# A change to a kernel

A Trainium2 kernel in raw Bass. Each change is traced through the code before it is run; then its result is given, and at the end why.

## The inputs

From the reference program:

~~~python
D_MODEL = 1024
BATCH = 1
SEQ = 512
DEPTH = 4
DEC_BATCH = 8
DEC_SEQ = 8
PAST_LEN = 1024
PAGE_SIZE = 128
N_MIXERS = 3
N_GMLP_LAYERS = (DEPTH + 2) // 3
N_CONV_LAYERS = (DEPTH + 1) // 3
N_MLA_LAYERS = DEPTH // 3
ALPHA = (2.0 * DEPTH) ** 0.25
BETA = (8.0 * DEPTH) ** -0.25
LN_EPS = 1e-5
RMS_EPS = 1e-6
GMLP_DIM = 2 * D_MODEL
GMLP_GROUPS = 8
GMLP_CHUNK = 128
CONV_WIDTH = 31
MLA_HEADS = 8
MLA_Q_RANK = 384
MLA_KV_RANK = 256
MLA_NOPE = 128
MLA_ROPE = 64
MLA_V = 128
ROPE_THETA = 10000.0
Q_BLOCK = 128
MLA_SCALE = (MLA_NOPE + MLA_ROPE) ** -0.5
FFN_DIM = ((8 * D_MODEL + 3 * 256 - 1) // (3 * 256)) * 256
kernel_name = 'hybrid_gmlp_conformer_mla_adaln_deepnorm_step'
~~~

The reference program's inputs, by name, type and shape:

~~~text
x_prompt: float32 [1, 512, 1024]
x_sample: float32 [8, 8, 1024]
cache_ckv: float32 [1, 80, 128, 256]
cache_krope: float32 [1, 80, 128, 64]
state_conv: float32 [1, 8, 30, 1024]
page_table: int32 [8, 8]
c_prompt: float32 [1, 1024]
c_sample: float32 [8, 1024]
ada_w: float32 [4, 1024, 6144]
ada_b: float32 [4, 6144]
ln_mix_g: float32 [4, 1024]
ln_mix_b: float32 [4, 1024]
ln_ffn_g: float32 [4, 1024]
ln_ffn_b: float32 [4, 1024]
ffn_w_gate: float32 [4, 1024, 2816]
ffn_w_up: float32 [4, 1024, 2816]
ffn_w_down: float32 [4, 2816, 1024]
gmlp_w_in: float32 [2, 1024, 4096]
gmlp_ln_g: float32 [2, 2048]
gmlp_ln_b: float32 [2, 2048]
gmlp_w_s: float32 [2, 8, 128, 128]
gmlp_b_s: float32 [2, 8, 128]
gmlp_w_out: float32 [2, 2048, 1024]
conv_w_pw1: float32 [1, 1024, 2048]
conv_b_pw1: float32 [1, 2048]
conv_w_dw: float32 [1, 31, 1024]
conv_b_dw: float32 [1, 1024]
conv_ln_g: float32 [1, 1024]
conv_ln_b: float32 [1, 1024]
conv_w_pw2: float32 [1, 1024, 1024]
conv_b_pw2: float32 [1, 1024]
mla_w_down: float32 [1, 1024, 704]
mla_g_q: float32 [1, 384]
mla_g_kv: float32 [1, 256]
mla_w_uq: float32 [1, 384, 1536]
mla_w_uk: float32 [1, 256, 8, 128]
mla_w_uv: float32 [1, 256, 8, 128]
mla_w_o: float32 [1, 1024, 1024]
~~~

## The kernel

This version passes the check below. Parts that the changes do not touch are left out, as marked.

~~~python
from contextlib import ExitStack
import numpy as np
import concourse.bass as bass
from concourse import mybir
F32 = mybir.dt.float32
F32R = mybir.dt.float32r
I32 = mybir.dt.int32
ACT = mybir.ActivationFunctionType
ALU = mybir.AluOpType
AX = mybir.AxisListType
P = 128
D = 1024
# ... lines 13 to 16 left out
TOK = SEQ + NS
HALF = TOK // 2
# ... lines 19 to 23 left out
FFN = 2816
# ... lines 25 to 40 left out
UNIT = 1024
SLOTS, BANKS = 5, 4
# ... lines 43 to 46 left out
PAIRED_FROM = 3
QK = KT // 2
HALF_UNIT = UNIT // 2
# ... lines 50 to 60 left out
def ada_used_by(l, m):
    return ADA_FIRST + sum(n for t, n in ada_groups(l)[0].items() if t <= m)
# ... lines 63 to 74 left out
class Tally:
    def __init__(self, start=0):
        self.n = start
    def up(self, k=1):
        self.n += k
        return self.n
# ... lines 81 to 89 left out
def half_cols(h):
    return slice(h * HALF, (h + 1) * HALF)
def trunk(nc, A, O):
    ctx = ExitStack()
    with ctx:
        def sem(name):
            return ctx.enter_context(nc.semaphore(name))
# ... lines 97 to 138 left out
        w_raw = at("w_raw", [P, SLOTS, UNIT], F32, top[0] - size([P, SLOTS, UNIT]))
        HB = 2 * KT * TOK * 4
# ... lines 141 to 144 left out
        a_hi = at("a_hi", [P, KT, TOK], F32R, a_at)
        a_lo = at("a_lo", [P, KT, TOK], F32R, a_at + HB // 2)
# ... lines 147 to 158 left out
        pr = lp("pr", [P, 2, HALF])
# ... lines 160 to 177 left out
        s4_hi = at("s4_hi", [P, HALF_UNIT], F32R, s4_at)
        s4_lo = at("s4_lo", [P, HALF_UNIT], F32R, s4_at + 4 * HALF_UNIT)
        s4_raw = at("s4_raw", [P, HALF_UNIT], F32, s4_at + 4 * HALF_UNIT)
        assert s4_at + 8 * HALF_UNIT <= hf_at
# ... lines 182 to 257 left out
        ms = Place(h_at, HB, "mla-h2")
# ... lines 259 to 290 left out
        pb = ctx.enter_context(nc.psum_tensor("pb", [P, 8, 512], F32))
        const_in = sem("const_in")
        const_made = sem("const_made")
        raw_full = [sem(f"raw_full{i}") for i in range(SLOTS)]
# ... lines 295 to 318 left out
        a_ready = sem("a_ready")
# ... lines 320 to 383 left out
        sp_ready = sem("sp_ready")
        sp_turned = sem("sp_turned")
        spt_act = sem("spt_act")
        spt_dve = sem("spt_dve")
        ctx_ready = sem("ctx_ready")
        ctx_turned = sem("ctx_turned")
        ctxs_done = sem("ctxs_done")
        se_ready = sem("se_ready")
        uv_full = sem("uv_full")
        fgb_in = sem("fgb_in")
        yt_ready = sem("yt_ready")
        yt_copied = sem("yt_copied")
        mv_ready = sem("mv_ready")
        sd_ready = sem("sd_ready")
        rs_ready = sem("rs_ready")
        xh_ready = sem("xh_ready")
        y_pool = sem("y_pool")
        y_dve = sem("y_dve")
        y_out = sem("y_out")
        out_done = sem("out_done")
        form_hi = sem("form_hi")
# ... lines 405 to 410 stand in the diff
        t_low = sem("t_low")
        t4_made = sem("t4_made")
        pair_kept = sem("pair_kept")
        pair_gated = sem("pair_gated")
        gated_hi = sem("gated_hi")
        def one(t, m, cols=slice(None)):
            return t[:, m, cols]
        def per_row(t, e, m):
            r = t[:, e % RING_T, m, :]
            return r[:, 0:1], r[:, 1:NC].unsqueeze(2).to_broadcast([P, DEC_B, DEC_T])
        def bt(ap):
            return ap.rearrange("p (b t) -> p b t", b=DEC_B)
        def full_s(ap):
            return ap[:, SAMPLES:].rearrange("p (b t) -> p b t", b=DEC_B)
        def one1(t, m, off):
            return t[:, off + m:off + m + 1]
        def wcols(w, k0, k1, c0, n):
            return w[k0 * P:k1 * P, c0:c0 + n].rearrange("(k p) n -> p k n", p=P)
        def ada_slot(l, p):
            return ada_w1[:, p % ADA1, :]
        def ada_place(p):
# ... lines 432 to 437 left out
        GU = ((0, 6), (6, 8), (14, 8))
        DCH = ((0, 256), (256, 256), (512, 192))
        class Plan:
# ... lines 441 to 446 left out
            def unit(self, *srcs, paired=False):
                u = len(self.srcs)
                self.srcs.append(srcs)
                self.words.append(sum(a.shape[1] * a.shape[2] for a in srcs))
# ... lines 451 to 520 left out
        def plan_conv(l):
            j = l // 3
            for m in range(KT):
                us = [plan.unit(wcols(A["conv_w_pw1"][j], 0, KT, (m + part_ * KT) * P, P)) for part_ in range(2)]
                if m == 0:
                    first = us
                elif m == 1:
                    plan.product(4)
                    for u in first + us:
# ... lines 530 to 556 left out
        def plan_ffn(l):
            wg, wu, wd = A["ffn_w_gate"][l], A["ffn_w_up"][l], A["ffn_w_down"][l]
            for n, (first, count) in enumerate(GU):
                for m in range(first, first + count):
                    if m == 1:
                        continue
                    if m in (PAIRED_FROM, first) and m:
                        plan.sums_begin(l, n)
                    us = [plan.unit(wcols(w, 0, KT, (m + e) * P, P), paired=m >= PAIRED_FROM)
                          for e in range(2 if m == 0 else 1) for w in (wg, wu)]
                    if m >= PAIRED_FROM:
# ... lines 568 to 581 left out
                if n < 2:
                    plan_down_all(wd, first, count)
                    plan.mark[l, "d", n] = len(plan.srcs)
            plan_down_norm(wd, GU[2][0], GU[2][1])
# ... lines 586 to 591 left out
        N_UNITS = len(plan.srcs)
        landed, slot_landed = [], [0] * SLOTS
        for u in range(N_UNITS):
            landed.append(16 * len(plan.srcs[u]) + slot_landed[plan.slot[u]])
            slot_landed[plan.slot[u]] = landed[u]
        block = ctx.enter_context(nc.Block())
        def turns_of(p, by_act):
            return [TURNS * p + i for i in range(TURNS) if (i in ACT_TURNS) == by_act]
        def turn_copied(n):
            by_act = n % TURNS in ACT_TURNS
            done = sum((i % TURNS in ACT_TURNS) == by_act for i in range(n + 1))
            return (turns_act if by_act else turns_dve), done
        def turn_dst(n):
            i = n % TURNS
            if i >= 8:
                return pgrT[:, (i - 8) * 512:(i - 7) * 512]
            return pgT[:, i // 4, i // 2 % 2, i % 2 * 512:(i % 2 + 1) * 512]
        expand_at = []
        turn_at = []
        stat_banks = {}
        tail_banks = {}
        aux_at = {}
# ... lines 614 to 619 stand in the diff
        def tail_rows(tt):
            return P if tt < TT - 1 else NS
        def v_order():
            for blk, tt in first_order(2):
                yield blk * 256, 256, tt, blk if tt == TT - 1 else None
            for b in range(V_BLOCKS):
                for ps, tts in enumerate(V_PASSES):
                    for tt in tts:
                        yield 512 + b * VW, VW, tt, 2 + 2 * b + ps if tt == tts[-1] else None
        def first_order(n_blocks):
            for tts in ((0, 1), (2, 3, 4)):
                for blk in range(2):
                    for tt in tts:
                        yield blk, tt
            for blk in range(2, n_blocks):
                for tt in range(TT):
                    yield blk, tt
        ada_b = A["ada_b"].rearrange("l (m c) -> (l m) c", c=P)
        loads = [
            (ident[:], A["c_ident"]),
            (stage[:, 0, :], ada_b[0:P]),
            (stage[0:DEPTH * ADA_M - P, 1, :], ada_b[P:]),
# ... lines 642 to 650 left out
        def _(sp):
            for dst, src in loads[0::2]:
                sp.dma_start(dst, src).then_inc(const_in, 16)
            U = Tally()
            def load_to(end):
                while U.n < end:
# ... lines 657 to 662 left out
                    for src in plan.srcs[u]:
                        words = src.shape[1] * src.shape[2]
                        sp.dma_start(w_raw[:, s, at_:at_ + words].rearrange("p (k n) -> p k n", k=src.shape[1]), src
                                     ).then_inc(raw_full[s], 16)
                        at_ += words
                    U.up()
            AP = Tally(KT)
# ... lines 670 to 692 left out
            def ffn(l):
                if l + 1 < DEPTH:
# ... lines 695 to 698 left out
                    for n, (first, count) in enumerate(GU):
                        for m in range(first + (first == 0), first + count):
# ... lines 701 to 712 left out
            a_n = Tally()
            for l in range(DEPTH):
                j, t = l // 3, 2 * l
                if l % 3 == 0:
                    for gg in range(2):
                        load_to(plan.mark[l, "v", gg])
                        if l == 0 and gg:
                            ada_to(0, KT + sum(ADA_V[:gg]) + ADA0)
                    for b in range(V_BLOCKS):
                        load_to(plan.mark[l, "v", 2 + b])
                        if l == 0:
                            for q in (2 + 2 * b, 3 + 2 * b):
                                ada_to(0, KT + sum(ADA_V[:q]) + ADA0)
                    sp.wait_ge(h_ready, 4 * t + 4)
                    for ph in range(2):
                        for g in range(4 * ph, 4 * ph + 4):
                            load_to(plan.mark[l, 0, 8] + 4 if g == 4 else plan.mark[l, ph, min(2 * (g % 4) + 3, 8)])
                            sp.wait_ge(a_ready, 8 + a_n.n - 4)
# ... lines 731 to 777 left out
                a_n.up(2 * FFN // P)
# ... lines 779 to 803 left out
        def _(pool):
            def split_to(end):
                while U.n < end:
                    u = U.n
                    s, w = plan.slot[u], plan.words[u]
                    pool.wait_ge(raw_full[s], landed[u])
                    nc.gpsimd.tensor_scalar(w_hi[:, s, 0:w], w_raw[:, s, 0:w], 1.0, 1.0, ALU.mult, ALU.mult
                                            ).then_inc(split_hi, 1)
                    pool.drain()
                    nc.gpsimd.tensor_tensor(w_lo[:, s, 0:w], w_raw[:, s, 0:w], w_hi[:, s, 0:w].bitcast(F32),
                                            ALU.subtract).then_inc(split_lo, 1)
                    U.up()
            U = Tally()
# ... lines 817 to 822 left out
            def conv(l):
                for m in range(KT):
                    split_to(plan.mark[l, min(m + 2, KT - 1)])
                    if m == 0:
                        pool.wait_ge(w4_in, 16 * QT)
                        diagonals(0)
                    pool.wait_ge(full_ready, m + 1)
                    if m >= 2:
                        pool.wait_ge(prod_used, m - 1)
                    win = full_s(full[:, m % 3, :])[:, :, 0:DEC_T]
                    win = bass.AP(tensor=win.tensor, offset=win.offset, ap=[*win.ap, [1, CW]])
                    nc.gpsimd.tensor_tensor(prods[m % 2][:], win, one(wdT, m).unsqueeze(1).unsqueeze(1)
                                            .to_broadcast([P, DEC_B, DEC_T, CW]), ALU.mult).then_inc(prod_ready, 1)
                    if m + 1 < KT:
                        if m:
                            pool.wait_ge(taps_done, m)
                        diagonals(m + 1)
                    if m == 3:
                        pool.wait_ge(xa_ready, 16 * (2 * l + 1))
                        xs = xa[:, :, SEQ:].rearrange("p m (b t) -> p m b t", b=DEC_B)
                        nc.gpsimd.tensor_tensor(xs, xs, gbw[:, :, 1:NC].unsqueeze(3)
                                                .to_broadcast([P, KT, DEC_B, DEC_T]), ALU.add).then_inc(bias_in, 1)
            FQ = Tally()
            def lower(out, src, hi, done):
# ... lines 847 to 863 stand in the diff
                for n in range(len(GU)):
                    ms = paired_tiles(n)
                    split_to(paired_units(l, ms[0])[0])
                    if n == 0:
                        pool.wait_ge(t_hi, 4 * l + 2)
                        lower(t3_lo[:], t3_raw[:], t3_hi[:], t_low)
                    forms_early(l, ms[0], FQ.n)
                    if n == 0:
                        pool.wait_ge(t_sum, 2 * l + 2)
                        nc.gpsimd.tensor_tensor(t4_raw[:], h_hi[:, QK:, half_cols(0)].bitcast(F32), hf[:, 1],
                                                ALU.subtract)
                        pool.drain()
# ... lines 876 to 888 stand in the diff
                    conv(l)
                elif l % 3 == 2:
                    split_to(plan.mark[l, "q"])
                    for q in range(4):
                        pool.wait_ge(ah_ready, q + 1)
                        hs = slice(2 * q, 2 * q + 2)
                        nc.gpsimd.tensor_tensor(a_lo[:, hs, 0:SEQ], qn[:, hs, 0:SEQ], a_hi[:, hs, 0:SEQ].bitcast(F32),
                                                ALU.subtract).then_inc(a_ready, 2)
                    pool.wait_ge(pg_used, 3)
                ffn(l)
            split_to(N_UNITS)
            pool.wait_ge(fgb_in, 32)
            for n, (tt, cols) in enumerate(((0, slice(0, D)), (1, slice(0, D)), (2, slice(0, 512)), (3, slice(0, 512)))):
                pool.wait_ge(xh_ready, n + 1)
                nc.gpsimd.tensor_tensor(yt[:, tt, cols], yt[:, tt, cols], fgb[:, 0, cols], ALU.mult)
                pool.drain()
                nc.gpsimd.tensor_tensor(yt[:, tt, cols], yt[:, tt, cols], fgb[:, 1, cols], ALU.add
                                        ).then_inc(y_pool, 1)
        @block.tensor
        def _(pe):
            U, G, X, AR, PR, AT, AB = [Tally() for _ in range(7)]
            def take_units(k):
# ... lines 911 to 916 left out
            HI, LO = Tally(), Tally()
# ... lines 918 to 927 left out
            def ada_pair(p, first, end, conv_bank=None):
# ... lines 929 to 931 left out
                elif first:
# ... lines 933 to 940 left out
                else:
                    buf, full = ada_slot(l, pl), ada_full1[pl % ADA1]
                    count = 16 * (sum(-(-(ada_ring(i) - pl % ADA1) // ADA1) for i in range(1, l)) + pl // ADA1 + 1)
                pe.wait_ge(full, count)
                for q in range(4):
                    last = mm(pb[CP * q:CP * (q + 1), AB.n, :], cact[:, k, :],
                              buf[:, q * 512:(q + 1) * 512], first, end)
# ... lines 948 to 979 left out
            def part_product(out, ks, w_at, parts, first, end, w_moves=False):
                for q, k in enumerate(ks):
                    s, cols = w_at(k)
                    wait_hi(s)
                    for e, part_at in enumerate(parts):
                        a = part_at(k)
                        lhsT, rhs = (a, w_hi[:, s, cols]) if w_moves else (w_hi[:, s, cols], a)
                        mm(out, lhsT, rhs, first and q == 0 and e == 0, False)
# ... lines 988 to 994 left out
            def half_product(slot, kt, h, act, waits=None, a_waits=None):
                b = acc_bank()
                hi, lo = act
                if waits is not None or a_waits is not None:
                    for k in range(0, kt, 4):
                        if a_waits is None:
                            pe.wait_ge(h_ready, 4 * waits + 2 * h + k // 4 + 1)
                        else:
                            pe.wait_ge(a_ready, 8 + a_waits + 8 * h + k + 4)
                        last = part_product(pb[:, b, 0:HALF], range(k, min(k + 4, kt)),
                                            lambda k: (slot, slice(k * P, (k + 1) * P)),
                                            (lambda k: hi[:, k, half_cols(h)], lambda k: lo[:, k, half_cols(h)]),
                                            k == 0, k + 4 >= kt)
                else:
                    last = product(pb[:, b, 0:HALF], range(kt), lambda k: (slot, slice(k * P, (k + 1) * P)),
                                   (lambda k: hi[:, k, half_cols(h)], lambda k: lo[:, k, half_cols(h)]))
# ... lines 1011 to 1019 left out
            def late_products(kt, late):
                slots = take_units(2)
                for k0, k1 in ((0, kt - late), (kt - late, kt)):
                    pe.wait_ge(a_ready, 8 + AR.n - 2 * (kt - k1))
                    for i in range(4):
                        if k0 == 0:
                            pe.wait_ge(acc_free, G.n + i + 1)
                        last = part_product(pb[:, (G.n + i) % BANKS, 0:HALF], range(k0, k1),
                                            lambda k: (slots[i // 2], slice(k * P, (k + 1) * P)),
                                            (lambda k: a_hi[:, k, half_cols(i % 2)],
                                             lambda k: a_lo[:, k, half_cols(i % 2)]), k0 == 0, k1 == kt)
# ... lines 1031 to 1034 left out
            def down(kt, late=0):
                if late:
                    late_products(kt, late)
                for m in range(2 if late else 0, KT):
                    (s,) = take_units(1)
                    for h in range(2):
                        pe.wait_ge(a_ready, 8 + AR.n - 1 + h)
                        half_product(s, kt, h, (a_hi, a_lo))
            PT, YR, SQ, NT, both_n = Tally(), Tally(), Tally(), Tally(1), Tally()
# ... lines 1044 to 1050 left out
            def second_stats_early():
                mean_p, sq_p = two_banks(NT.n, 1)
                cols = half_cols(1)
# ... lines 1054 to 1056 left out
            def second_stats():
                mean_p, sq_p = [pb[:, b, 0:HALF] for b in stat_banks[NT.n, 1]]
                cols = half_cols(1)
# ... lines 1060 to 1110 left out
            def first_halves(t, h, slots):
                def step(i, ks, b, kind, start, end):
                    w, wait = (w_lo, wait_lo) if kind == "lh" else (w_hi, wait_hi)
                    a = h_lo if kind == "hl" else h_hi
                    return pieces(pb[:, b, 0:HALF], ks, lambda k: (slots[i], slice(k * P, (k + 1) * P)),
                                  lambda k: a[:, k, half_cols(h)], w, wait, start, end, False)
# ... lines 1117 to 1135 left out
            def conv_stats(h):
                mean_p, sq_p = two_banks("conv", h)
                cols = half_cols(h)
# ... lines 1139 to 1149 left out
            def down_norm(kt, by_half=False, late=0, between=None, early=()):
                slots = list(early)
                if by_half and between is None:
                    for h in range(2):
                        cols = half_cols(h)
                        for part_ in range(4):
                            pe.wait_ge(a_ready, 8 + AR.n - 16 + 8 * h + 2 * part_ + 2)
                            for i in range(4):
# ... lines 1158 to 1163 left out
                                last = part_product(pb[:, (G.n + i) % BANKS, 0:HALF], range(2 * part_, 2 * part_ + 2),
                                                    lambda k: (slots[i], slice(k * P, (k + 1) * P)),
                                                    (lambda k: a_hi[:, k, cols], lambda k: a_lo[:, k, cols]),
# ... lines 1167 to 1174 left out
                for m in range(len(slots), 4):
                    slots += take_units(1)
                    if by_half:
                        if between is not None:
                            between(m)
                        half_product(slots[m], kt, 0, (a_hi, a_lo), a_waits=AR.n - 16)
                        continue
                    for h in range(2):
                        pe.wait_ge(a_ready, 8 + AR.n - 1 + h)
                        half_product(slots[m], kt, h, (a_hi, a_lo))
                if by_half and between is not None:
                    for s in slots:
                        half_product(s, kt, 1, (a_hi, a_lo), a_waits=AR.n - 16)
                slots = []
                for m in range(4):
                    slots += take_units(1)
                    half_product(slots[m], kt, 0, (a_hi, a_lo))
                mean_p, sq_p = two_banks(NT.n, 0)
                cols = half_cols(0)
# ... lines 1194 to 1197 left out
                for k0, k1 in ((0, kt // 2), (kt // 2, kt)):
                    last = part_product(pb[:, b, 0:HALF], range(k0, k1),
                                        lambda k: (slots[0], slice(k * P, (k + 1) * P)),
                                        (lambda k: a_hi[:, k, half_cols(1)], lambda k: a_lo[:, k, half_cols(1)]),
# ... lines 1202 to 1212 left out
                for m in range(1, 4):
                    half_product(slots[m], kt, 1, (a_hi, a_lo))
# ... lines 1215 to 1223 left out
            def down_last(kt):
                slots = late_products(kt, 1)
                for m in range(2, 4):
                    slots += take_units(1)
                    for h in range(2):
                        half_product(slots[m], kt, h, (a_hi, a_lo))
                slots = []
                first_tiles = {0: (0, 1), 1: (2, 3), 2: (4,), 3: ()}
                for m in range(4):
                    slots += take_units(1)
                    half_product(slots[m], kt, 0, (a_hi, a_lo))
# ... lines 1235 to 1237 left out
                for m in range(4):
# ... lines 1239 to 1242 left out
                    half_product(slots[m], kt, 1, (a_hi, a_lo))
# ... lines 1244 to 1254 left out
            FQ = Tally()
# ... lines 1256 to 1265 left out
            def paired_products(l):
                q = FQ.n
                s_g, s_u = take_units(2)
                h0, h1 = half_cols(0), half_cols(1)
# ... lines 1270 to 1278 left out
                form_product(1, cut(w_hi, s_g, 0), cut(w_lo, s_g, 0), tokens(h_hi, 0, h0), tokens(h_lo, 0, h0),
# ... lines 1280 to 1282 left out
                form_product(6, cut(w_hi, SLOTS - 1, HALF_UNIT), cut(w_lo, SLOTS - 1, HALF_UNIT),
# ... lines 1284 to 1289 left out
                form_product(7, cut(w_hi, s_u, 0), cut(w_lo, s_u, 0), turned(t3_hi), turned(t3_lo),
                             (form_lo_pool, 5 * q + 2))
                form_product(2, cut(w_hi, s_g, HALF_UNIT), cut(w_lo, s_g, HALF_UNIT), tokens(h_hi, QK, h0),
# ... lines 1293 to 1297 left out
                form_product(4, cut(w_hi, s_u, HALF_UNIT), cut(w_lo, s_u, HALF_UNIT), turned(t4_hi), turned(t4_lo),
                             (form_lo_pool, 5 * q + 3))
                FQ.up()
            def gate_up(n, l):
# ... lines 1302 to 1318 left out
                if n == len(GU) - 1:
# ... lines 1320 to 1365 left out
            def gmlp(l):
# ... lines 1367 to 1392 left out
                def spatial(i):
# ... lines 1394 to 1396 left out
                    for tt in range(4):
                        last = mm(pb[:, b, tt * P:(tt + 1) * P], vn[:, g % 2, tt, mt * P:(mt + 1) * P],
                                  one(wsT, g), True, True)
# ... lines 1400 to 1402 left out
                    mm(pb[:, b, 0:NS], vn[:, g % 2, 4, mt * P:(mt + 1) * P], one(wssT, g),
# ... lines 1404 to 1416 left out
            VN = Tally()
            def conv(l):
# ... lines 1419 to 1422 left out
                def third_pair():
                    for n, s in enumerate(take_units(2)):
                        for h in range(2):
                            at_ = G.n + 2 * h + n
                            pe.wait_ge(acc_free, at_ + 1)
                            last = product(pb[:, at_ % BANKS, 0:HALF], range(KT),
                                           lambda k: (s, slice(k * P, (k + 1) * P)),
                                           (lambda k: h_hi[:, k, half_cols(h)], lambda k: h_lo[:, k, half_cols(h)]))
# ... lines 1431 to 1488 left out
            def mla(l):
# ... lines 1490 to 1657 left out
                for p in range(PAIRS):
# ... lines 1659 to 1661 left out
                    else:
                        early = take_units(1)
                        half_product(early[0], KT, 0, (a_hi, a_lo), a_waits=AR.n)
# ... lines 1665 to 1698 left out
            for l in range(DEPTH):
                (gmlp, conv, mla)[l % 3](l)
                for n, (first, count) in enumerate(GU):
# ... lines 1702 to 1705 left out
                if l + 1 < DEPTH:
                    down_norm(GU[2][1], late=1)
                else:
                    down_last(GU[2][1])
        @block.scalar
        def _(act):
            fn = nc.scalar.activation
            G, Q, SV, VNA, KA, LA = Tally(), Tally(), Tally(), Tally(), Tally(), Tally()
# ... lines 1714 to 1725 left out
            YR, MN = Tally(), Tally()
            def square(m0, m1, h):
                act.wait_ge(y_ready, YR.up())
                fn(sq[:, m0:m1, half_cols(h)], xa[:, m0:m1, half_cols(h)], ACT.Square).then_inc(sq_ready, 1)
# ... lines 1730 to 1768 left out
            def residuals(t, n0=0, n1=2 * KT):
                act.wait_ge(h_ready, 4 * (t + 1))
                for n in range(n0, n1):
                    h, m = divmod(n, KT)
                    fn(xa[:, m, half_cols(h)], xa[:, m, half_cols(h)], ACT.Identity,
# ... lines 1774 to 1797 left out
                    rows = tail_rows(tt)
                    standard(yt[:, tt, 0:512] if tt < TT - 1 else pb[0:rows, tail_banks["spare"], :],
                             rows, tt, slice(0, 512))
            def gate(q, b, func, **kw):
                act.wait_ge(acc_free, G.n - 2 + BANKS)
                act.wait_ge(acc_ready, G.n + 1)
                fn(sg[:, q, :], pb[:, b, 0:HALF], func, **kw).then_inc(sg_ready, 1)
                G.up(2)
            def first_gates():
                for q in range(2):
                    gate(q, G.n % BANKS, ACT.Silu)
            FQ = Tally()
            def form_raw(u):
                act.wait_ge(raw_full[plan.slot[u]], landed[u])
            def upper_gate(l, m):
                ug, _ = paired_units(l, m)
                form_raw(ug)
                fn(w_hi[:, plan.slot[ug], :], w_raw[:, plan.slot[ug], :], ACT.Copy).then_inc(form_hi, 1)
            def upper_up(l, m):
                _, uu = paired_units(l, m)
                form_raw(uu)
                fn(w_hi[:, plan.slot[uu], HALF_UNIT:], w_raw[:, plan.slot[uu], HALF_UNIT:], ACT.Copy
# ... lines 1820 to 1832 stand in the diff
                for h in (1, 0):
                    if h:
                        act.wait_ge(pair_gated, FQ.n)
                    else:
                        act.wait_ge(acc_free, BANKS + G.n)
                    fn(one(a_hi, m, half_cols(h)), pr[:, h, :], ACT.Copy).then_inc(gated_hi, 1)
            def ffn_gates(n, l):
                t, ms = 2 * l + 1, paired_tiles(n)
                free = plan.sums_free[l, n]
                free = free[1] if isinstance(free, tuple) else plan.freed[free]
                first, _ = GU[n]
                if n == 0:
                    for dst, src, at_ in ((t1_hi, t1_raw, 1), (t3_hi, t3_raw, 1)):
                        act.wait_ge(t_sum, 2 * l + at_)
                        fn(dst[:], src[:], ACT.Copy).then_inc(t_hi, 1)
                    first_gates()
                    residuals(t, 0, 5)
                    gate(0, G.n % BANKS, ACT.Silu)
                upper_gate(l, ms[0])
                upper_up(l, ms[0])
                upper_sums(l, ms[0], FQ.n, free)
                if n == 0:
                    act.wait_ge(t_sum, 2 * l + 2)
                    act.wait_ge(acc_ready, plan.mark[l, "turned"])
                    fn(h_hi[:, 0:QK, half_cols(1)], hf[:, 1], ACT.Copy).then_inc(t_hi, 1)
# ... lines 1858 to 1864 stand in the diff
                        act.wait_ge(t_lo_dve, 2 * l + 2)
                        fn(t4_hi[:], t4_raw[:], ACT.Copy).then_inc(t_hi, 1)
                    act.wait_ge(acc_free, BANKS + G.n)
                    act.wait_ge(acc_ready, G.n + 1)
                    fn(sg[:, 0, :], pb[:, G.n % BANKS, 0:HALF], ACT.Copy).then_inc(pair_kept, 1)
                    if m != ms[0]:
                        gated_upper(m - 1 - first)
                    if n == 0:
                        residuals(t, 10 + 2 * (m - ms[0]), 11 + 2 * (m - ms[0]))
                    if m != ms[-1]:
                        upper_gate(l, m + 1)
                        upper_up(l, m + 1)
                        upper_sums(l, m + 1, FQ.n + 1)
                    for e in range(2):
                        act.wait_ge(acc_free, BANKS + G.n + 5 + e)
                        fn(sg[:, e, :], sg[:, e, :], ACT.Silu).then_inc(sg_ready, 1)
                    if n == 0:
                        residuals(t, 11 + 2 * (m - ms[0]), 12 + 2 * (m - ms[0]))
                    G.up(7)
                    FQ.up()
                gated_upper(ms[-1] - first)
            def conv_gate(m, q):
# ... lines 1887 to 1901 left out
            def gmlp(l):
# ... lines 1903 to 1916 left out
                def normalise_v(g):
# ... lines 1918 to 1920 left out
                    if g >= 2:
                        act.wait_ge(a_ready, 8 + KA.n + 4 * (g - 1))
# ... lines 1923 to 1927 left out
                for g in range(GROUPS):
                    for i in (2 * g, 2 * g + 1):
                        for h in range(2):
# ... lines 1931 to 1933 left out
                            if i >= 2 and h == 0:
                                act.wait_ge(a_ready, 8 + KA.n + 2 * (i - 1))
                            fn(u_sb[i % 2][:, half_cols(h)], pb[:, G.n % BANKS, 0:HALF], ACT.Gelu
# ... lines 1937 to 1960 left out
            def conv(l):
# ... lines 1962 to 1978 left out
                for m in range(KT):
# ... lines 1980 to 1986 left out
                    cols = slice(0, TOK) if m < KT - 1 else half_cols(0)
# ... lines 1988 to 1990 left out
                fn(sqy[:, (KT - 1) % 2, half_cols(1)], yc[:, KT - 1, half_cols(1)], ACT.Square).then_inc(ysq_ready, 1)
                for h in range(2):
# ... lines 1993 to 1996 left out
                    for m in range(KT):
# ... lines 1998 to 2000 left out
                        if h and i == 0:
                            act.wait_ge(a_ready, KA.n + 8 + 4 * (g + 1))
                        if i % 2 == 0:
                            act.wait_ge(yn_ready, 4 * h + m // 2 + 1)
                        for dst in (hf[:, g, i, :], a_hi[:, m, half_cols(h)]):
                            last = fn(dst, yc[:, m, half_cols(h)], ACT.Silu,
# ... lines 2007 to 2020 left out
            def mla(l):
# ... lines 2022 to 2095 left out
                for p in range(PAIRS):
                    if p == 2:
                        act.wait_ge(pg_used, 2)
                        for q in range(4):
                            hs = slice(2 * q, 2 * q + 2)
                            fn(a_hi[:, hs, 0:SEQ], qn[:, hs, 0:SEQ], ACT.Copy).then_inc(ah_ready, 1)
# ... lines 2102 to 2119 left out
            for l in range(DEPTH):
                (gmlp, conv, mla)[l % 3](l)
                apply(2 * l + 1, first_gates)
                for n, (first, count) in enumerate(GU):
# ... lines 2124 to 2133 left out
        def _(dve):
            v = nc.vector
            G, X, XR, SG = Tally(), Tally(), Tally(), Tally()
            ST, SQ, LA, GB = Tally(), Tally(), Tally(), [Tally(), Tally()]
# ... lines 2138 to 2144 left out
            def split(hi, lo, src):
                v.tensor_copy(hi, src)
                dve.drain()
                return v.tensor_tensor(lo, src, hi.bitcast(F32), ALU.subtract)
            dve.sem_inc(acc_free, BANKS)
            dve.sem_inc(aux_free, BANKS)
            dve.sem_inc(a_ready, 8)
# ... lines 2152 to 2174 left out
            AC, PR = Tally(), Tally()
# ... lines 2176 to 2235 left out
            SQ, HF = Tally(), Tally()
            def add_norm(e, m, h):
# ... lines 2238 to 2241 left out
                y = one(xa, m, slice(h * HALF, h * HALF + w))
# ... lines 2243 to 2245 left out
                if h:
                    dve.drain()
                    ys = one(xa, m, slice(SEQ, TOK))
# ... lines 2249 to 2251 left out
            def sums(n, m0, m1, h):
                v.reduce_sum(part[:, 0, n, half_cols(h)], xa[:, m0:m1, half_cols(h)].rearrange("p m t -> p t m"), AX.X)
            def squares(n, m0, m1, h, done):
                dve.wait_ge(sq_ready, SQ.n + done)
                v.reduce_sum(part[:, 1, n, half_cols(h)], sq[:, m0:m1, half_cols(h)].rearrange("p m t -> p t m"), AX.X)
                dve.drain().then_inc(part_ready, 1)
            class Stats:
                def __init__(self, h, done):
# ... lines 2260 to 2263 left out
                    v.tensor_tensor(self.rstd, self.rstd, sqt[:, h, :], ALU.subtract)
# ... lines 2265 to 2270 left out
                def normalise(self, m0, m1, src=xa, done=n_ready):
                    x = src[:, m0:m1, half_cols(self.h)]
                    v.tensor_tensor(x, x, self.mean.unsqueeze(1).to_broadcast([P, m1 - m0, HALF]), ALU.subtract)
# ... lines 2274 to 2289 left out
            def first_half(g):
                dve.wait_ge(hf_ready, HF.up())
                ms = slice(4 * g, 4 * g + 4)
                v.tensor_tensor(h_lo[:, ms, half_cols(0)], hf[:, g], h_hi[:, ms, half_cols(0)].bitcast(F32),
                                ALU.subtract).then_inc(h_ready, 1)
            def second_half(p):
# ... lines 2296 to 2299 left out
                v.tensor_tensor(h_lo[:, ms, half_cols(1)], src, h_hi[:, ms, half_cols(1)].bitcast(F32),
                                ALU.subtract).then_inc(h_ready if p % 2 else h_pair, 1)
# ... lines 2302 to 2307 left out
            def down_norm(e, early=None, by_half=False, between=None, added=False):
# ... lines 2309 to 2336 left out
                first = Stats(0, 5)
                first.invert()
                first.normalise(0, 2)
                first.normalise(2, 4)
                add_norm(e, 4, 1)
                first.normalise(4, 6)
                first_half(0)
                first.normalise(6, KT)
# ... lines 2345 to 2362 left out
            def down_last(e):
# ... lines 2364 to 2410 left out
                for tt in range(2, TT):
                    n = tail_rows(tt)
                    ps = pb[0:n, tail_banks[tt, 1], :]
                    v.scalar_tensor_tensor(out=ps, in0=ps, scalar=mv[0:n, tt, 0:1], in1=fgb[0:n, 0, 512:],
                                           op0=ALU.subtract, op1=ALU.mult)
# ... lines 2416 to 2421 left out
                dve.drain()
                v.tensor_tensor(yt[0:NS, TT - 1, 0:512], ps, fgb[0:NS, 1, 0:512], ALU.add).then_inc(y_dve, 1)
            def down(e, ahead=None):
                dve.wait_ge(xa_ready, 16 * (e + 1))
                for m in range(KT):
                    for h in range(2):
                        add_norm(e, m, h)
                        if ahead is not None and (m, h) in ((KT - 3, 1), (KT - 1, 0)):
                            ahead((m, h) == (KT - 1, 0))
            def gated_product(h, q):
                dve.wait_ge(acc_ready, G.n + 2)
                dve.wait_ge(sg_ready, SG.up())
                v.tensor_tensor(pr[:, q, :], pb[:, (G.n + 1) % BANKS, 0:HALF], sg[:, q, :], ALU.mult
                                ).then_inc(acc_free, 2)
                G.up(2)
            def gated_split(m, h, q):
                dve.drain()
                split(one(a_hi, m, half_cols(h)), one(a_lo, m, half_cols(h)), pr[:, q, :]).then_inc(a_ready, 1)
            def gated(m, h, q):
                gated_product(h, q)
                gated_split(m, h, q)
# ... lines 2443 to 2461 stand in the diff
                v.tensor_tensor(s4_raw[:], w_raw[:, s_g, HALF_UNIT:], pb[:, sum_banks[l][1], :], ALU.subtract
                                ).then_inc(form_sum, 1)
            def form_low(l, q, e):
                part_ = slice(e * HALF_UNIT, (e + 1) * HALF_UNIT)
                dve.wait_ge(form_hi, 6 * q + 4 - e)
                v.tensor_tensor(w_lo[:, SLOTS - 1, part_], pb[:, sum_banks[l][e], :],
                                w_hi[:, SLOTS - 1, part_].bitcast(F32), ALU.subtract).then_inc(form_lo_dve, 1)
            def form_lows(l, q):
                for e in (1, 0):
                    form_low(l, q, e)
            def ahead_of(l, n):
                def ahead(last_):
                    if last_:
                        form_lows(l, FQ.n)
# ... lines 2476 to 2493 stand in the diff
                v.tensor_tensor(u23, p6, sg[:, 0, :], ALU.add).then_inc(acc_free, 2)
                dve.drain()
                dve.wait_ge(acc_ready, G.n + 3)
                v.tensor_tensor(u4, p5, u23, ALU.add)
                if m != ms[-1]:
                    form_sums(l, m + 1, q + 1)
                dve.drain()
                dve.wait_ge(acc_ready, G.n + 4)
                v.tensor_tensor(u23, p7, u23, ALU.add)
                dve.drain()
                v.tensor_tensor(c22, p5, u23, ALU.add).then_inc(acc_free, 2)
                dve.wait_ge(acc_ready, G.n + 5)
                v.tensor_tensor(c11, p2, sg[:, 0, :], ALU.add).then_inc(acc_free, 1)
                if m != ms[-1]:
                    form_low(l, q + 1, 1)
                dve.wait_ge(acc_ready, G.n + 6)
                v.tensor_tensor(c12, p3, u4, ALU.add).then_inc(acc_free, 1)
                if m != ms[-1]:
                    form_low(l, q + 1, 0)
                dve.drain()
                dve.wait_ge(sg_ready, SG.up(2))
# ... lines 2515 to 2518 left out
                v.tensor_tensor(pr[:, 0, :], p4, c11, ALU.mult).then_inc(acc_free, 1)
                G.up(7)
                FQ.up()
            def gate_up(n, l):
                more = l + 1 < DEPTH
                first, ms = GU[n][0], paired_tiles(n)
                if n == 0:
# ... lines 2526 to 2528 left out
                    v.tensor_tensor(t1_raw[:], hf[:, 0], h_hi[:, 0:QK, half_cols(0)].bitcast(F32), ALU.subtract)
                    dve.drain()
                    v.tensor_tensor(t1_raw[:], t1_raw[:], h_lo[:, 0:QK, half_cols(0)].bitcast(F32), ALU.subtract)
                    v.tensor_tensor(t3_raw[:], hf[:, 1], hf[:, 0], ALU.subtract)
                    dve.drain().then_inc(t_sum, 1)
                    v.tensor_tensor(hf[:, 1], hf[:, 1], t1_raw[:], ALU.subtract)
                    dve.drain().then_inc(t_sum, 1)
                    ada_pairs(l + 1, ADA_FIRST * more)
                    for m in range(2):
                        gated(m, 1, m)
                    dve.wait_ge(t_hi, 4 * l + 1)
                    v.tensor_tensor(t1_lo[:], t1_raw[:], t1_hi[:].bitcast(F32), ALU.subtract).then_inc(t_lo_dve, 1)
                    form_sums(l, ms[0], FQ.n)
                    gated(2, 1, 0)
                    dve.wait_ge(t_hi, 4 * l + 3)
                    v.tensor_tensor(h_lo[:, 0:QK, half_cols(1)], hf[:, 1], h_hi[:, 0:QK, half_cols(1)].bitcast(F32),
                                    ALU.subtract).then_inc(t_lo_dve, 1)
                    form_lows(l, FQ.n)
                    gated(2, 0, 1)
                for m in ms:
                    paired(l, m, ms, first)
# ... lines 2550 to 2556 stand in the diff
                    v.tensor_tensor(pb[NS:, G.n % BANKS, 0:w], pb[NS:, G.n % BANKS, 0:w], v_low[NS:, 0:w], ALU.add
                                    ).then_inc(low_added, 1)
                dve.wait_ge(v_ready, VV.up())
                for gg in range(c0 // 256, (c0 + w) // 256):
                    last_ = v.bn_stats(bst[:, tt, gg, :], v_sb[:, tt, gg * 256:(gg + 1) * 256])
                last_.then_inc(acc_free, 1)
                G.up()
            def gmlp_first():
                for n in range(4):
                    gmlp_v(n // 2 * 256, 256, n % 2)
            def sample_pairs(both):
                dve.drain()
                v.tensor_copy(both[:, :, 0:NS], h_lo[:, :, SEQ:])
                v.tensor_copy(both[:, :, NS:], h_hi[:, :, SEQ:]).then_inc(both_ready, 1)
            def gmlp(l):
                j = l // 3
                sample_pairs(h_both_v)
                v.memset(wss_raw[:], 0.0).then_inc(ws_zero, 1)
                for n, (c0, w, tt, q) in enumerate(v_order()):
                    if n >= 4:
                        gmlp_v(c0, w, tt)
# ... lines 2578 to 2613 left out
                def gated_tile(i):
# ... lines 2615 to 2629 left out
                    for cols, src in parts:
                        v.tensor_copy(a_hi[:, m, cols], src)
                    dve.drain()
                    for cols, src in parts:
                        last_ = v.tensor_tensor(a_lo[:, m, cols], src, a_hi[:, m, cols].bitcast(F32), ALU.subtract)
                    dve.drain().then_inc(a_ready, 2)
# ... lines 2636 to 2651 left out
            VV, VO = Tally(), Tally()
# ... lines 2653 to 2668 left out
            def conv(l):
# ... lines 2670 to 2689 left out
                v.tensor_tensor(gbw[:, :, 1:], gbw[:, :, 1:], gbw[:, :, 0:1].to_broadcast([P, KT, NC - 1]),
                                ALU.subtract)
# ... lines 2692 to 2697 left out
                def complete(m):
                    fs = full_s(full[:, m % 3, :])
                    v.tensor_copy(fs[:, :, 0:CTX], one(stT, m).rearrange("p (b r) -> p b r", b=DEC_B))
# ... lines 2701 to 2703 left out
                def sample_taps(m):
                    ys = bt(one(yc, m, slice(SEQ, TOK)))
# ... lines 2706 to 2713 left out
                def taps(m):
# ... lines 2715 to 2725 left out
                    v.tensor_scalar(one(yc, m, slice(0, SEQ)), pb[:, aux(), :], one1(par, m, C_DW), None, ALU.add
# ... lines 2727 to 2734 left out
                v.tensor_scalar(one(yc, m, half_cols(0)), pb[:, aux(), 0:HALF], bd, None, ALU.add).then_inc(aux_free, 1)
                dve.drain().then_inc(yc_ready, 1)
                sample_taps(m)
                first = Stats(0, 1)
                first.invert()
                dve.wait_ge(last_tile, 1)
                v.tensor_scalar(one(yc, m, slice(HALF, SEQ)), pb[:, G.n % BANKS, 0:SEQ - HALF], bd, None, ALU.add)
                dve.drain().then_inc(yc_ready, 1)
                def lower(h, p):
                    ms = slice(2 * p, 2 * p + 2)
                    dve.wait_ge(hfc_ready, 4 * h + p + 1)
                    v.tensor_tensor(a_lo[:, ms, half_cols(h)], hf[:, p // 2, 2 * (p % 2):2 * (p % 2) + 2],
                                    a_hi[:, ms, half_cols(h)].bitcast(F32), ALU.subtract)
                    dve.drain().then_inc(a_ready, 2)
                for p in range(4):
                    first.normalise(2 * p, 2 * p + 2, yc, yn_ready)
# ... lines 2751 to 2792 left out
            def mla(l):
# ... lines 2794 to 2805 left out
                def latents(n, t0, t1):
# ... lines 2807 to 2819 left out
                    v.tensor_tensor(kr2[:, t0:t1, 0, 0:half], ra, rb, ALU.subtract)
# ... lines 2821 to 2858 left out
                def rotate(tt):
# ... lines 2860 to 2868 left out
                    v.tensor_tensor(ra, ra, rb, ALU.subtract)
# ... lines 2870 to 2875 left out
                def evac_q(h, hf_):
                    dve.wait_ge(acc_ready, G.n + 1)
                    v.tensor_copy(qn[:, h, half_cols(hf_)], pb[:, G.n % BANKS, 0:HALF]).then_inc(acc_free, 1)
# ... lines 2879 to 2989 left out
                def sample_values():
                    dve.wait_ge(acc_ready, G.n + 1)
                    split(a_hi[:, :, SEQ:], a_lo[:, :, SEQ:], pb[:, G.n % BANKS, :].rearrange("p (h t) -> p h t", h=HEADS)
                          ).then_inc(acc_free, 1)
                    dve.drain().then_inc(a_ready, 8)
# ... lines 2995 to 3012 left out
            for l in range(DEPTH):
                (gmlp, conv, mla)[l % 3](l)
                more = l + 1 < DEPTH
                for n in range(len(GU)):
# ... lines 3017 to 3070 left out
~~~

## The check

Each version is built for the chip and then run in the instruction-level simulator with its race detector on. The run must end, and the outputs must be finite and agree with the reference within bounds. A version can fail by a data race, a semaphore race, a deadlock, NaN or inf, wrong values, a read of memory that it has not written, or a refusal by the build. The simulator fills memory that was never written with NaN and refuses most reads of bytes that still belong to an earlier tile.

## Change 1, to the kernel above

~~~diff
--- before.py
+++ after.py
@@ -405,6 +405,7 @@
         form_lo_pool = sem("form_lo_pool")
         form_lo_dve = sem("form_lo_dve")
         form_sum = sem("form_sum")
+        form_s3 = sem("form_s3")
         t_sum = sem("t_sum")
         t_hi = sem("t_hi")
         t_lo_dve = sem("t_lo_dve")
@@ -614,6 +615,8 @@
         sum_banks = {}
         def paired_units(l, m):
             return plan.mark[l, "m", m] - 2, plan.mark[l, "m", m] - 1
+        def a_before(l):
+            return sum((32 if i % 3 == 0 else 16) + 2 * FFN // P * (i < l) for i in range(l + 1))
         def paired_tiles(n):
             first, count = GU[n]
             return range(max(first, PAIRED_FROM), first + count)
@@ -847,17 +850,32 @@
                 nc.gpsimd.tensor_tensor(out, src, hi.bitcast(F32), ALU.subtract).then_inc(done, 1)
             def forms_early(l, m, q):
                 sg_, su = [plan.slot[u] for u in paired_units(l, m)]
-                pool.wait_ge(form_sum, 4 * q + 3)
+                pool.wait_ge(form_sum, 3 * q + 1)
+                ug, uu = paired_units(l, m)
+                pool.wait_ge(raw_full[sg_], landed[ug])
+                nc.gpsimd.tensor_tensor(w_raw[:, su, 0:HALF_UNIT], w_raw[:, sg_, 0:HALF_UNIT],
+                                        w_raw[:, su, 0:HALF_UNIT], ALU.subtract)
+                pool.drain().then_inc(form_s3, 1)
+                pool.wait_ge(form_sum, 3 * q + 2)
                 pool.wait_ge(form_hi, 6 * q + 1)
                 lower(w_lo[:, sg_, 0:HALF_UNIT], w_raw[:, sg_, 0:HALF_UNIT], w_hi[:, sg_, 0:HALF_UNIT], form_lo_pool)
                 pool.wait_ge(form_hi, 6 * q + 5)
                 for e in range(2):
                     part_ = slice(e * HALF_UNIT, (e + 1) * HALF_UNIT)
                     lower(w_lo[:, su, part_], w_raw[:, su, part_], w_hi[:, su, part_], form_lo_pool)
-            def forms_late(l, m, q):
+            AH = Tally()
+            def gated_lower(m):
+                for h in (1, 0):
+                    pool.wait_ge(gated_hi, AH.up())
+                    nc.gpsimd.tensor_tensor(one(a_lo, m, half_cols(h)), pr[:, h, :],
+                                            one(a_hi, m, half_cols(h)).bitcast(F32), ALU.subtract
+                                            ).then_inc(a_ready, 1)
+            def forms_late(l, m, q, ms, first):
                 sg_, _ = [plan.slot[u] for u in paired_units(l, m)]
-                pool.wait_ge(form_sum, 4 * q + 4)
+                pool.wait_ge(form_sum, 3 * q + 3)
                 lower(w_lo[:, sg_, HALF_UNIT:], w_raw[:, sg_, HALF_UNIT:], w_hi[:, sg_, HALF_UNIT:], form_lo_pool)
+                if m != ms[0]:
+                    gated_lower(m - 1 - first)
                 pool.wait_ge(form_hi, 6 * q + 6)
                 lower(s4_lo[:], s4_raw[:], s4_hi[:], form_lo_pool)
             def ffn(l):
@@ -876,13 +894,14 @@
                         nc.gpsimd.tensor_tensor(t4_raw[:], t4_raw[:], h_lo[:, QK:, half_cols(0)].bitcast(F32), ALU.add)
                         pool.drain().then_inc(t4_made, 1)
                     for m in ms:
-                        forms_late(l, m, FQ.n)
+                        forms_late(l, m, FQ.n, ms, GU[n][0])
                         if n == 0 and m == ms[0]:
                             pool.wait_ge(t_hi, 4 * l + 4)
                             lower(t4_lo[:], t4_raw[:], t4_hi[:], t_low)
                         FQ.up()
                         if m != ms[-1]:
                             forms_early(l, m + 1, FQ.n)
+                    gated_lower(ms[-1] - GU[n][0])
                     U.up(2 * len(ms))
             for l in range(DEPTH):
                 if l % 3 == 1:
@@ -1820,13 +1839,13 @@
                    ).then_inc(form_hi, 1)
             def upper_sums(l, m, q, free=None):
                 _, uu = paired_units(l, m)
-                act.wait_ge(form_sum, 4 * q + 2)
+                act.wait_ge(form_sum, 3 * q + 2)
                 if free is not None:
                     act.wait_ge(*free)
                 for e in (1, 0):
                     fn(w_hi[:, SLOTS - 1, e * HALF_UNIT:(e + 1) * HALF_UNIT], pb[:, sum_banks[l][e], :], ACT.Copy
                        ).then_inc(form_hi, 1)
-                act.wait_ge(form_sum, 4 * q + 3)
+                act.wait_ge(form_s3, q + 1)
                 fn(w_hi[:, plan.slot[uu], 0:HALF_UNIT], w_raw[:, plan.slot[uu], 0:HALF_UNIT], ACT.Copy
                    ).then_inc(form_hi, 1)
             def gated_upper(m):
@@ -1858,7 +1877,7 @@
                     gate(1, G.n % BANKS, ACT.Silu)
                     residuals(t, 5, 10)
                 for m in ms:
-                    act.wait_ge(form_sum, 4 * FQ.n + 4)
+                    act.wait_ge(form_sum, 3 * FQ.n + 3)
                     fn(s4_hi[:], s4_raw[:], ACT.Copy).then_inc(form_hi, 1)
                     if n == 0 and m == ms[0]:
                         act.wait_ge(t4_made, l + 1)
@@ -2443,19 +2462,18 @@
             def ffn_first():
                 for m in range(2):
                     gated_product(0, m)
-            FQ, AH = Tally(), Tally()
+            FQ = Tally()
             def form_sums(l, m, q):
                 (s_g, s_u), (b_1, b_2) = [plan.slot[u] for u in paired_units(l, m)], sum_banks[l]
-                g1, u1 = w_raw[:, s_g, 0:HALF_UNIT], w_raw[:, s_u, 0:HALF_UNIT]
+                g1 = w_raw[:, s_g, 0:HALF_UNIT]
                 ug, uu = paired_units(l, m)
                 dve.wait_ge(raw_full[s_u], landed[uu])
                 if q:
                     dve.wait_ge(form_hi, 6 * q - 2)
-                v.tensor_tensor(pb[:, b_1, :], u1, w_raw[:, s_u, HALF_UNIT:], ALU.add).then_inc(form_sum, 1)
+                v.tensor_tensor(pb[:, b_1, :], w_raw[:, s_u, 0:HALF_UNIT], w_raw[:, s_u, HALF_UNIT:], ALU.add).then_inc(form_sum, 1)
                 dve.wait_ge(raw_full[s_g], landed[ug])
                 dve.drain()
                 v.tensor_tensor(pb[:, b_2, :], pb[:, b_1, :], g1, ALU.subtract).then_inc(form_sum, 1)
-                v.tensor_tensor(u1, g1, u1, ALU.subtract).then_inc(form_sum, 1)
             def form_last(l, m):
                 s_g = plan.slot[paired_units(l, m)[0]]
                 dve.drain()
@@ -2476,18 +2494,13 @@
                     else:
                         form_sums(l, paired_tiles(n)[0], FQ.n)
                 return ahead
-            def gated_lower(m):
-                for h in (1, 0):
-                    dve.wait_ge(gated_hi, AH.up())
-                    v.tensor_tensor(one(a_lo, m, half_cols(h)), pr[:, h, :], one(a_hi, m, half_cols(h)).bitcast(F32),
-                                    ALU.subtract).then_inc(a_ready, 1)
             def paired(l, m, ms, first):
                 q = FQ.n
                 p1, p6, p5, p7, p2, p3, p4 = [pb[:, (G.n + i) % BANKS, 0:HALF] for i in range(7)]
                 u23, u4, c11, c12, c22 = pr[:, 0, :], sg[:, 1, :], sg[:, 0, :], sg[:, 1, :], pr[:, 1, :]
                 form_last(l, m)
-                if m != ms[0]:
-                    gated_lower(m - 1 - first)
+                if m != PAIRED_FROM:
+                    dve.wait_ge(a_ready, 8 + a_before(l) + 2 * m)
                 dve.wait_ge(pair_kept, q + 1)
                 dve.wait_ge(acc_ready, G.n + 2)
                 dve.drain()
@@ -2550,7 +2563,6 @@
                     ada_pairs(l + 1, ada_behind(l + 1, m))
                     if more and m == max(ada_groups(l + 1)[0]):
                         ada_part()
-                gated_lower(ms[-1] - first)
             def gmlp_v(c0, w, tt):
                 if tt == TT - 1:
                     dve.wait_ge(low_copied, LA.up())
~~~

### Trace

1. The diff, hunk by hunk.
 - New semaphore `form_s3`; new helper `a_before(l)`, a count for `a_ready`.
 - Pool `forms_early`: waits on `form_sum` 3q+1, waits raw_full of the gate unit, writes `w_raw[:, su, 0:HALF_UNIT]` = g1 − u1, drains, increments `form_s3`; then waits 3q+2.
 - `gated_lower` moves from DVE to Pool, called in `forms_late` between the two `lower` calls, and once after the loop over `ms`.
 - ACT waits renumbered: 3q+2, `form_s3` q+1, 3q+3.
 - DVE `form_sums` loses its third operation (3 `form_sum` increments per pair, not 4); `paired` waits `a_ready` at 8 + a_before(l) + 2m if m != PAIRED_FROM; the final `gated_lower` goes.

2. Count of `form_sum`. Per pair DVE gives b_1 (3q+1), b_2 (3q+2), and `form_last` s4_raw (3q+3). In `paired(m)`, `form_last` runs first, then `form_sums(m+1)` later, so the order is 3q+1, 3q+2, 3q+3, 3(q+1)+1. For q=0: 1, 2, 3, then 4, 5, 6. All printed users match.

3. Who reads u1 while Pool overwrites it? DVE reads `w_raw[:, s_u, 0:HALF_UNIT]` for b_1, which increments at 3q+1; Pool waits for 3q+1. b_2 reads `pb[b_1]` and g1, not u1. Pool reads g1 beside DVE's read, two reads. `form_last` reads `w_raw[:, s_g, HALF_UNIT:]`, untouched. ACT `upper_up` reads only `HALF_UNIT:` of the up unit. No conflict here.

4. The lower part of slot su is read by ACT after `form_s3` q+1, given at Pool's drain. Pool `lower` on it waits `form_hi` 6q+5, after the drain. ACT's five forms: gate, up-half, two sums, S3 = 5; s4 = 6. Consistent with `form_last`'s value 6q+6.

5. Does ACT's wait on 3q+2 for the sums still give order? e=1 reads b_2, e=0 reads b_1, both written by then. For Pool, the 3q+2 wait before lowering the gate low half covers `w_lo` only; g1 is read by `lower` as well. Fine.

6. Raw slot reuse: SP refills a slot on another engine's progress (left out, lines 657–662). DVE formerly wrote u1 last before Pool's `lower`; Pool still lowers the same parts afterward. DVE's read of g1 for b_2 is before 3q+2, waited by Pool. `form_lo_pool` still counts 5 per pair: gate low, two up, gate high, s4. PE waits 5q+2, 5q+3 stay: order is gate low 1, up 2 and 3, gate high 4, s4 5. Unchanged.

7. Does `pb` face a Pool access? Pool reads `pr`, `a_hi` and writes `a_lo`, all SBUF. Operands fp32/F32R in SBUF; GPSIMD bars PSUM, and `lower` already runs such a subtract on Pool.

8. `gated_lower` on Pool: waits `gated_hi` at AH.up(). ACT makes two `gated_hi` increments per pair in order h=1, h=0, matching the loop `for h in (1, 0)`. Pool reads pr[:, h], a_hi. DVE must not overwrite `pr` before Pool has read it. DVE writes `u23 = pr[:, 0]` in `paired(m)` for m+1, after `a_ready` wait 8 + a_before(l) + 2m.

9. Value of that wait. a_before(0): i=0: 32 + 5632/128·(0<0)=32. a_before(1): 32+44+16 = 92; precedence: `2 * FFN // P` = 44, times bool. `a_ready` unit: FFN = 22 tiles × 2 = 44. At l=0 gMLP: GROUPS 8 × 2 tiles × 2 = 32. At conv: h_ready-like 4 pairs × 2 halves × 2 = 16. At mla: 16: `a_ready` 8 by Pool in 4×2 plus 8 by `sample_values`. l=3 is gMLP 32. Consistent with the code.

10. Tile m: before `paired(m)`, tiles 0..m−1 are gated, with tiles 0,1,2 by `gated` two each. So 2m includes both halves of tile m−1. At m=4: 8 increments, the last two from Pool for tile 3. At m=6, first of n=1: waits 12, tile 5's two, done by Pool's trailing `gated_lower`. At m=14: 28. m=3 is skipped: there the previous writers of `pr` are DVE's own `gated` calls. Does tile 3's own predecessor need ordering? No other-engine reader of pr. Good; `m != PAIRED_FROM` covers m=6 and 14.

11. Does `a_ready` get all increments in order for PE? PE waits cumulative values 8 + ... per half. Formerly DVE alone incremented inside the FFN. Now mixed: DVE's `gated(2, 0, 1)` runs before `form_last` of tile 3, and Pool's first increment requires `gated_hi` 1, ACT after `pair_gated`, DVE later. So increments are ordered: DVE tile 2 complete? `gated_split` ends with an increment attached to the operation; a later DVE drain in `form_last` precedes. Then Pool's.

12. Next edge: from Pool's last increments of layer l FFN to DVE's/Pool's first of layer l+1: those need `a_hi` free from PE's down products, which wait for the full count. Ordered. At n-th group to the next, all Pool. Within `gated_hi`, ACT alone.

13. Deadlock test around `pr`. DVE at `paired(m)`, m=4, q=1: `form_last` (3q+3 = 6), then waits a_ready for tile 3. Pool: after forms_late(q=0), forms_early(q=1) waits form_sum 4 and 5 (given in paired(3)), form_hi 7 and 11, then forms_late waits form_sum 6, given by DVE before its wait. Lowers, then gated_lower waits `gated_hi` 1, 2. ACT: in loop m=4: waits form_sum 6, does s4, then waits `acc_free` BANKS+G.n and `acc_ready` G.n+1, writes `sg[:,0]`, then gated_upper(3). `acc_ready` G.n+1 is p1 by PE for pair 4, needing only gate forms: `form_lo_pool` 5q+1. Closed: Pool has given that in forms_early before. gated_upper h=1 waits `pair_gated` FQ.n=1, given in paired(3). h=0 waits `acc_free` G.n+BANKS, paired(3)'s last. Then Pool finishes; DVE proceeds.

14. Pool's wait `form_hi` 6q+6 for s4 follows gated_lower; ACT issues s4 before gated_upper, so no ring. PE may wait for s4's lower form (p3) while ACT's gated_upper needs p1 only. No ring. `acc_free` for the p1 bank comes from the prior pair. No ring.

15. Group end: Pool's trailing `gated_lower` after m=5 waits ACT's `gated_upper(ms[-1])`, which follows the Silu. DVE then goes to `down`, whose PE products wait `a_ready`; Pool supplies. But `forms_early` of group n+1 comes after `split_to(...)` for down units: those wait for raw loads only; SP refill is driven by PE progress. Previously Pool split down units before gating of the last tile was done; now Pool blocks on gated_hi first. Does the last pair's PE work need units Pool has yet to split? PE's pair products use only forms of q, all lowered before. ACT's `residuals` use no Pool output. Closed.

16. Does Pool's `U.up` / SP's refill matter in the block? SP's loading of slots depends on left-out waits; the wait could only be on split or PE progress, not on a later one.

17. Race on `a_lo`: group 1's tile slots m−first reuse slots 0.. in `a_lo` after PE's down of group 0. Writer of `a_lo` slot 0 in group 1 was DVE behind `gated_hi`; ACT's `a_hi` write of the same slot must be behind PE's use. Before, DVE had also consumed the down results of group 0 before `paired(6)`. On Pool, the chain is: `gated_hi` comes from ACT after `pair_gated` from `paired(6)` on DVE, itself after `down`'s `acc_ready` waits. So PE's reads finished. Closed for group 1 and, the same way, group 2.

18. Race of DVE `down`'s other work on `pr`, or of `gated_product` in the next FFN, with Pool's last read of `pr`: `down_norm`'s PE waits for `a_ready` complete before results reach DVE, so the reads are done. `c22 = pr[:, 1]` in `paired` follows the new wait. `sg[:, 1]` is untouched by Pool. For overlays of `pr`, `down` work that touches other memory is left out but cannot begin `add_norm` before PE.

19. DVE's `ada_pairs` and `ada_part` after `paired` previously came before the final `gated_lower`; whether they touch `pr` or `a_lo` is left out; they already ran with `pr` live. `ahead(form_sums)` for group n+1 writes `pb` b_1, b_2 and waits form_hi 6q−2: S3's form number 5 of the previous is 6q−1, so 6q−2 covers sums read by ACT; `form_low` is DVE's own. Unchanged.

20. First-trip guard on S3: at q, Pool writes u1 after landed[uu], seen via DVE's wait then form_sum; gate landed waited directly. A direct raw wait for su by Pool is missing, but the semaphore chain gives it: DVE waited raw_full[s_u] before 3q+1. A later refill increment of raw_full[s_g] cannot come before Pool's wait, because its own later `lower` holds the slot. Closed.

21. Forecast: nothing fails in the printed lines. The riskiest access is Pool's read of `pr` against DVE's write of `u23`; `dve.wait_ge(a_ready, 8 + a_before(l) + 2 * m)` closes it. Residual risk lies in unseen refill lines.

Verdict before the run: it passes the check (chance of passing: 77 in 100).

### Result

The version passed the check. It also gave the right result on a Trainium2 chip.

## Why change 1 passed

A near version failed with a data race:

~~~text
RaceCondition: Single-core race (core 0)
WRITE(w_lo_64) without proper synchronization with prior op READ(w_raw_65) which is DVE instruction #400, but this WRITE is only synchronized with DVE instructions through #399.
Prior Instruction I-32894 : DVE TensorTensor out=[dt.float32@pb_set+2048:[[4096, 128], [1, 512]]] in=[dt.float32@pb_set+3584:[[4096, 128], [1, 512]], dt.float32@w_raw_65_set:[[5120, 128], [1, 512]]] op=AluOpType.subtract  update:S[form_sum]++1
[cut]
~~~

From that version to this one:

~~~diff
--- before.py
+++ after.py
@@ -857,4 +857,5 @@
                                         w_raw[:, su, 0:HALF_UNIT], ALU.subtract)
                 pool.drain().then_inc(form_s3, 1)
+                pool.wait_ge(form_sum, 3 * q + 2)
                 pool.wait_ge(form_hi, 6 * q + 1)
                 lower(w_lo[:, sg_, 0:HALF_UNIT], w_raw[:, sg_, 0:HALF_UNIT], w_hi[:, sg_, 0:HALF_UNIT], form_lo_pool)
@@ -872,4 +873,5 @@
             def forms_late(l, m, q, ms, first):
                 sg_, _ = [plan.slot[u] for u in paired_units(l, m)]
+                pool.wait_ge(form_sum, 3 * q + 3)
                 lower(w_lo[:, sg_, HALF_UNIT:], w_raw[:, sg_, HALF_UNIT:], w_hi[:, sg_, HALF_UNIT:], form_lo_pool)
                 if m != ms[0]:
~~~

The tightest place is Pool's in-place lowering of the gate slot. The message sets a WRITE of `w_lo` against a READ of `w_raw`, so the two names overlap there. `lower(w_lo[:, sg_, 0:HALF_UNIT], ...)` therefore destroys g1, which DVE still reads in `v.tensor_tensor(pb[:, b_2, :], pb[:, b_1, :], g1, ALU.subtract)`. The message's operands fit that instruction: `pb_set+3584` is bank 7, `pb_set+2048` is bank 4, and the input is the first 512 words of slot 0.

The old kernel waited for 4q+3, an increment that came after this subtraction. Here `pool.wait_ge(form_sum, 3 * q + 2)` takes its place. In the near version Pool had only 3q+1, given by the b_1 sum, which fits "only synchronized with DVE instructions through #399". `form_hi` 6q+1 cannot stand in, because ACT's copy waits only for the raw load.

The second restored wait, 3q+3, guards the upper gate half, which `form_last` reads; its omission alone was not run. The rule comes from the message and the code: an overwrite must wait for an increment that covers the last foreign read.

The moved `gated_lower` holds through `dve.wait_ge(a_ready, 8 + a_before(l) + 2 * m)`, which stands before `pr` is rewritten.

The trace in hindsight. The forecast was right. Steps 2 to 6 reached the needed waits, but step 5 missed what 3q+2 protects. Its "covers `w_lo` only; g1 is read by `lower` as well. Fine" is false: the message shows that the `w_lo` write hits `w_raw` bytes, so the wait also protects DVE's g1 read. Step 6 names that read, though only for refill. Step 4 gives the value 6q+6 to `form_last`, which waits on no `form_hi`; the wait stands in Pool's `forms_late`. The count of six forms is right.

Step 10's "tiles 0,1,2 by `gated` two each" is false: `gated` runs once each for tiles 0 and 1, and twice for tile 2. The other halves' products come from `ffn_first`; their splits are left out. The count 2m was not harmed.

Steps 16 and 20 rest on SP lines left out, and step 13's 5q+1 on a PE line left out. The pass settles those doubts for this run, as does the chip's right result.

To carry over. When work moves from one engine to another and a semaphore is renumbered, check each in-place or aliased overwrite against the other engine's last read of those bytes, and confirm that the new wait value comes after that read.
